# A change to a kernel

A Trainium2 kernel in raw Bass. Each change is traced through the code before it is run; then its result is given, and at the end why.

## The inputs

From the reference program:

~~~python
D_MODEL = 1024
BATCH = 1
SEQ = 256
DEPTH = 1
DEC_BATCH = 8
DEC_SEQ = 8
PAST_LEN = 2048
PAGE_SIZE = 128
HG_W = D_MODEL // 2
HG_DK = 128
HG_DV = 128
HG_H = HG_W // HG_DK
HG_CHUNK = 64
RW_W = D_MODEL - HG_W
RW_N = 64
RW_H = RW_W // RW_N
RW_DECAY_LORA = 64
RW_A_LORA = 64
RW_G_LORA = 128
HG_COLS = 2 * HG_H * HG_DK + 2 * HG_H * HG_DV
RW_COLS = 3 * RW_W + RW_DECAY_LORA + RW_A_LORA + RW_G_LORA
MIX_W = HG_H * HG_DV + RW_W
N_EXPERTS = 32
TOP_K = 4
D_FF = D_MODEL
SWIGLU_LIMIT = 7.0
SWIGLU_ALPHA = 1.702
MOE_BLOCK = 128
NORM_EPS = 1e-6
RW_GN_EPS = 64e-5
kernel_name = "hymba_style_hgrn2_rwkv7_moe_step"
F32 = jnp.float32
_drawn_inputs = setup_inputs
def setup_inputs(seed: int = 0) -> dict:
    key = jax.random.key(seed)
    keys = jax.random.split(key, 32)
    ks = iter([keys[j] for j in range(32)])
    def nrm(shape, s):
        return jax.random.normal(next(ks), shape, F32) * s
    L = DEPTH
    return {
        "x_prompt": nrm((BATCH, SEQ, D_MODEL), 1.0),
        "x_sample": nrm((DEC_BATCH, DEC_SEQ, D_MODEL), 1.0),
        "state_hgrn": nrm((L, DEC_BATCH, HG_H, HG_DK, HG_DV), 0.5),
        "state_rwkv": nrm((L, DEC_BATCH, RW_H, RW_N, RW_N), 0.2),
        "state_shift": nrm((L, DEC_BATCH, D_MODEL), 1.0),
        "norm_mix": 1.0 + nrm((L, D_MODEL), 0.05),
        "w_in": nrm((L, D_MODEL, HG_COLS + RW_COLS), D_MODEL ** -0.5),
        "lb_logits": nrm((L + 1, HG_H * HG_DK), 1.0),
        "hg_norm_w": 1.0 + nrm((L, HG_DV), 0.05),
        "rw_mu": jax.random.uniform(next(ks), (L, RW_COLS), F32, 0.0, 1.0),
        "rw_w0": nrm((L, RW_W), 0.5),
        "rw_w2": nrm((L, RW_DECAY_LORA, RW_W), 0.1),
        "rw_a0": nrm((L, RW_W), 0.1),
        "rw_a2": nrm((L, RW_A_LORA, RW_W), 0.1),
        "rw_g2": nrm((L, RW_G_LORA, RW_W), RW_G_LORA ** -0.5),
        "rw_k_k": 0.85 + nrm((L, RW_W), 0.05),
        "rw_k_a": 1.0 + nrm((L, RW_W), 0.05),
        "rw_r_k": nrm((L, RW_H, RW_N), 0.1),
        "rw_lnx_w": 1.0 + nrm((L, RW_W), 0.05),
        "rw_lnx_b": nrm((L, RW_W), 0.01),
        "w_out": nrm((L, MIX_W, D_MODEL), MIX_W ** -0.5),
        "norm_ffn": 1.0 + nrm((L, D_MODEL), 0.05),
        "w_router": nrm((L, D_MODEL, N_EXPERTS), D_MODEL ** -0.5),
        "b_router": nrm((L, N_EXPERTS), 0.01),
        "w_gate_up": nrm((L, N_EXPERTS, D_MODEL, 2 * D_FF), D_MODEL ** -0.5),
        "b_gate_up": nrm((L, N_EXPERTS, 2 * D_FF), 0.01),
        "w_down": nrm((L, N_EXPERTS, D_FF, D_MODEL), D_FF ** -0.5),
        "b_down": nrm((L, N_EXPERTS, D_MODEL), 0.01),
        "norm_final": 1.0 + nrm((D_MODEL,), 0.05),
    }
def setup_inputs(seed=0):
    import zlib
    import numpy as np
    out = dict(_drawn_inputs(seed))
    spreads = {}
    factors = {'rw_k_k': 3.363, 'b_gate_up': 8.0, 'b_down': 8.0}
    for name, (base, spread) in spreads.items():
        noise = np.random.default_rng([zlib.crc32(name.encode()), seed]).standard_normal(out[name].shape)
        drawn = base * np.exp(spread * noise) if base else spread * noise
        out[name] = __import__('jax').numpy.asarray(drawn.astype(out[name].dtype))
    for name, factor in factors.items():
        out[name] = (out[name] * factor).astype(out[name].dtype)
    return out
~~~

## The kernel

This version passes the check below. Parts that the changes do not touch are left out, as marked.

~~~python
import math
from contextlib import ExitStack
import concourse.bass as bass
from concourse import mybir
P = 128
F32 = mybir.dt.float32
F32R = mybir.dt.float32r
I32 = mybir.dt.int32
U32 = mybir.dt.uint32
ALU = mybir.AluOpType
ACT = mybir.ActivationFunctionType
AX = mybir.AxisListType
DM = 1024
KT = DM // P
# ... lines 15 to 22 left out
NE, TOPK, DFF = 32, 4, 1024
# ... lines 24 to 28 left out
NPAIR, NQUAD = NE // 2, NE // 4
NGU, NDN, NWS = 4, 2, 8
TORD = (2, 0, 1)
# ... lines 32 to 54 left out
def psum_units():
# ... lines 56 to 70 left out
    add("hT", KT, ended=False)
# ... lines 72 to 208 left out
    before, had = [], {}
# ... lines 210 to 214 left out
def build(nc, A, O):
    ctx = ExitStack()
    with ctx:
# ... lines 218 to 220 left out
        def S(name):
            if name not in sems:
                sems[name] = ctx.enter_context(nc.semaphore(name))
            return sems[name]
        def later(name, n, dt):
            return ctx.enter_context(nc.sbuf_tensor(name, [P, n], dt, side="right"))
        with nc.sbuf_tensor("hTb", [P, KT * NTP], F32, side="right") as hTb, \
# ... lines 228 to 231 left out
        later("y_pad", KT * NTP - 2048, F32)
# ... lines 233 to 237 left out
        def slot(i):
            return at(2048 * (i % NSLOT), 2048).rearrange("p (c n) -> p c n", c=KT)
# ... lines 240 to 327 left out
        sout = [t.rearrange("p (j k) -> p j k", j=4) for t in (mix[:, 0:512], mix[:, 512:1024], hTb[:, KT * NTP - 1024:KT * NTP - 512], hTb[:, KT * NTP - 512:KT * NTP])]
# ... lines 329 to 342 left out
        wr2 = w2a2[:, :].rearrange("p (c g e) -> p c g e", c=KT, g=2)
# ... lines 344 to 346 left out
        wr = sb("wr", [P, KT, NE])
# ... lines 348 to 374 left out
        yhi = hTb[:, KT * NTP - 1024:KT * NTP].rearrange("p (g d) -> p g d", g=2)
# ... lines 376 to 379 left out
        nf2 = sb("nf2", [P, KT])
# ... lines 381 to 574 left out
        def _(pe):
# ... lines 576 to 586 left out
            def turn_rows(tile_, c_):
                tn_ = 72 if tile_ == 2 else P
                last_ = nc.tensor.transpose(bank("hT", c_)[:, P * tile_:P * tile_ + tn_], h[0:tn_, tile_, P * c_:P * c_ + P],
# ... lines 590 to 608 left out
            def proj_part(n_, c0, c1):
                j, chunk, k = PROJ[n_]
                if c0 == 0:
# ... lines 612 to 614 left out
                for c in range(c0, c1):
                    if n_ == 0:
                        pe.wait_ge(S("hT_ready"), c + 1)
                    last_ = mm(b_[:, 0:nn], slot(chunk)[:, c, P * k:P * k + P], hT[:, c, 0:nn], start=(c == 0), stop=(c == KT - 1))
                if c1 == KT:
                    filled(last_, "proj")
            def proj(n0, n1):
                for n_ in range(n0, n1):
                    proj_part(n_, 0, KT)
# ... lines 624 to 775 left out
            def product(stage, i, lhs, rhs, rows, cols):
                k_ = upto(i - 1)
                b_ = [free(stage, k_), free(stage, k_ + 1)]
                for x_ in range(8):
                    for a_ in range(2):
                        for p_ in range(2):
                            r_, c_ = half(rows(a_, p_)), half(cols(a_, p_))
                            last_ = mm(b_[p_][c_, half(x_)], lhs[p_][r_, x_, :], rhs[p_][r_, x_, :], start=True, stop=True)
# ... lines 784 to 840 left out
            proj_part(24, 4, KT)
# ... lines 842 to 844 left out
            proj_part(25, 4, KT)
# ... lines 846 to 849 left out
            proj_part(26, 4, KT)
# ... lines 851 to 854 left out
            proj_part(27, 4, KT)
# ... lines 856 to 869 left out
            proj_part(28, 4, KT)
# ... lines 871 to 891 left out
            proj_part(29, 4, KT)
# ... lines 893 to 977 left out
            def out_part(x, c0, c1):
                tile_, half_ = XO[x]
                tn_, to_ = TN[tile_], TOFF[tile_]
                if c0 == 0:
# ... lines 982 to 984 left out
                if c1 == KT:
                    pe.wait_ge(S("x1_wo1_in"), 32)
                    pe.wait_ge(S("mix_rw"), TORD.index(tile_) + 1)
                for c_ in range(c0, c1):
                    lhs_ = hq[:, c_, to_:to_ + tn_] if c_ < 4 else yy[tile_][:, c_ - 4, :]
                    for h_ in ((0, 1) if tile_ == 2 else (half_,)):
                        o_ = bank("xo", x)[64 * h_:64 * h_ + 64, :] if tile_ == 2 else bank("xo", x)[:, :]
                        last_ = mm(o_, lhs_, wo[c_ // 4][:, c_ % 4, 512 * h_:512 * h_ + 512],
                                   start=(c_ == 0), stop=(c_ == KT - 1))
                if c1 == KT:
                    filled(last_, "xo")
            def centered(n_):
                tile_ = TORD[n_]
# ... lines 998 to 1003 left out
            def variance(n_):
                tile_ = TORD[n_]
# ... lines 1006 to 1008 left out
            def turn(x):
# ... lines 1010 to 1013 left out
                for c_ in range(8 if tile_ == 2 else 4):
                    last_ = nc.tensor.transpose(b_[:, tn_ * c_:tn_ * c_ + tn_], h[0:tn_, tile_, 512 * w_ + P * c_:512 * w_ + P * c_ + P],
                                                ident[0:tn_, 0:tn_])
                filled(last_, "h2T")
            def logits(n_):
                tile_ = TORD[n_]
# ... lines 1020 to 1023 left out
                for c_ in range(KT):
                    h_ = c_ % 2
                    last_ = mm(b_[64 * h_:64 * h_ + 64, 0:tn_], wr2[:, c_].rearrange("p g e -> p (g e)"), hT[:, c_, to_:to_ + tn_],
                               start=(c_ < 2), stop=(c_ >= 6))
                filled(last_, "logit")
            def fold(n_):
                tn_ = TN[TORD[n_]]
# ... lines 1031 to 1034 left out
            def ranks(u_):
                b_ = free("rank", u_)
                pe.wait_ge(S("msk_ready"), 2 + u_)
                for n_ in ((0, 1) if u_ == 0 else (2,)):
                    tile_ = TORD[n_]
                    tn_, o_ = TN[tile_], slice(NE * tile_, NE * tile_ + NE)
                    for m_ in range(n_):
                        e_ = TORD[m_]
                        mm(b_[0:tn_, o_], ones[0:TN[e_], 0:tn_], msk[0:TN[e_], e_, :], start=(m_ == 0), stop=False)
                    last_ = mm(b_[0:tn_, o_], strict[0:tn_, 0:tn_], msk[0:tn_, tile_, :], start=(n_ == 0), stop=True)
                if u_:
                    for n_ in range(3):
                        tn_ = TN[TORD[n_]]
                        last_ = mm(b_[0:1, 96:96 + NE], ones[0:tn_, 0:1], msk[0:tn_, TORD[n_], :], start=(n_ == 0), stop=(n_ == 2))
# ... lines 1049 to 1097 left out
                                    last_ = mm(o_, vtok[r_, tile_, head(j_, p_)], Rk_[p_][r_, 4 * tile_ + j_, :],
                                               start=False, stop=True, skip_group_check=True)
                            if (j_, k_) == (3, 1):
                                if swap == 0:
                                    last_.then_inc(S("y_part"), 1)
                                else:
                                    filled(last_, "Y0")
            own_values(0)
            send(3)
            centered(0)
            pe.wait_ge(S("y_part"), 2)
            own_values(1)
            chain(1)
            variance(0)
            out_part(1, 0, 2)
            chain(2)
            out_part(1, 2, 4)
            chain(3)
            centered(1)
            out_part(2, 0, 4)
            variance(1)
            centered(2)
            pe.wait_ge(S("S_ready"), 4)
            b = free("pst", 0)
            for j in range(4):
                last = nc.tensor.transpose(b[0:64, P * j:P * j + P], sS[4][:, j, :], ident[:, :])
            filled(last, "pst")
            out_part(0, 0, KT)
            variance(2)
            out_part(1, 4, KT)
            out_part(2, 4, KT)
            turn(0)
            out_part(3, 0, 4)
            logits(0)
            turn(1)
            turn(2)
            out_part(4, 0, 4)
            fold(0)
            logits(1)
            out_part(3, 4, KT)
            fold(1)
            out_part(4, 4, KT)
            turn(3)
            ranks(0)
            turn(4)
            logits(2)
            bG, bU, bD, bGT, bUT, bX, bY = banks[0], banks[1], banks[2], banks[3], banks[4], banks[5], banks[6:8]
            def rows_of(tile_, c):
                return h[0:TN[tile_], tile_, 256 * (c // 2) + c % 2:256 * (c // 2) + 256:2]
            def gather_chunk(o, c, tiles, first):
                for tile_ in tiles:
                    last_ = mm(o, rows_of(tile_, c), sel[tile_][0:TN[tile_], :], start=(first and tile_ == TORD[0]),
                               stop=(tile_ == TORD[2]), skip_group_check=True)
                return last_
            def gather(q, part):
                pe.wait_ge(S("sel_ready"), q + 2)
                pe.wait_ge(S("xg_ready"), 4 * q + part)
                for x in range(2):
                    last_ = gather_chunk(bX[:, 256 * x:256 * x + 256], 2 * part + x, TORD, True)
                last_.then_inc(S("gathered"), 1)
            def arrived(*piece):
                k = PLACE[piece]
                pe.wait_ge(S(f"w{k % NWS}_in"), 16 * (k // NWS + 1))
                return wslot[k % NWS]
            def up_chunk(b0, b1, toks, w, c):
                for b_, o in ((b0, 0), (b1, DFF)):
                    for half in range(2):
                        o_ = 2 * DFF * (c % 2) + o + NCOL * half
                        last_ = mm(b_[64 * half:64 * half + 64, :], toks, w[:, o_:o_ + NCOL], start=(c == 0), stop=(c == KT - 1))
                return last_
            def up(e, c):
                w = arrived("up", e, c // 2)
                t0 = 256 * c + CAP * (e % 4)
                last_ = up_chunk(bG, bU, xg[e // 4 % 2][:, t0:t0 + CAP], w, c)
                if c % 2:
                    last_.then_inc(S("w_used"), 1)
            def turn_up(e):
                pe.wait_ge(S("gu_read"), 2 * (e + 1))
                if e:
                    pe.wait_ge(S("g1"), e)
                    pe.wait_ge(S("h1_ready"), e)
                else:
                    pe.wait_ge(S("xg_ready"), 4)
                for src, b_ in ((gs, bGT), (us_, bUT)):
                    for q in range(4):
                        last_ = nc.tensor.transpose(b_[:, P * q:P * q + P], src[:, q:NCOL:4], ident[:, :])
                    last_.then_inc(S("gu_turned"), 1)
            def down_part(ab, j, w, flip):
                for q in range(4):
                    lhs = h1[:, ab, P * q + 64 * j:P * q + 64 * j + 64]
                    for half in range(2):
                        o, r = DM * q + NCOL * half, 64 * (half ^ flip)
                        last_ = mm(bD[r:r + 64, :], lhs, w[:, o:o + NCOL], start=(j == 0 and q == 0), stop=(j == 1 and q == 3))
                return last_
            def down(e, j):
                w = arrived("down", e, j)
                down_part(e % 2, j, w, e % 2).then_inc(S("w_used"), 1)
            def turn_gates(p, n):
                pe.wait_ge(S("selg_ready"), n)
                if p:
                    pe.wait_ge(S("acc_added"), 5 * p)
                else:
                    pe.wait_ge(S("gateT_ready"), 1)
                for tile_ in range(3):
                    tn_ = TN[tile_]
                    last_ = nc.tensor.transpose(bY[0][:, TOFF[tile_]:TOFF[tile_] + tn_],
                                                selg[0:tn_, tile_, :, :].rearrange("p n s -> p (n s)"), ident[0:tn_, 0:tn_])
                last_.then_inc(S("selg_turned"), 1)
            def slot_gates(p):
                pe.wait_ge(S("selg_ready"), p + 1)
                if p:
                    pe.wait_ge(S("acc_added"), 5 * p)
                else:
                    pe.wait_ge(S("sout_ready"), 4)
                for tile_ in TORD:
                    tn_ = TN[tile_]
                    last_ = mm(bY[1][:, 0:2], selg[0:tn_, tile_, :, :].rearrange("p n s -> p (n s)"), gate[0:tn_, tile_, 2 * p:2 * p + 2],
                               start=(tile_ == TORD[0]), stop=(tile_ == TORD[2]))
                last_.then_inc(S("gates_turned"), 1)
            def split_rows(o, u, r, stop, gs_=None):
                tile_, half = OUT[u]
                for y_ in (yhir, ylor):
                    for g in gs_ or ((0, 1) if tile_ == 2 else (half,)):
                        last_ = mm(o[:, :], scatr[r[g], g, P * tile_:P * tile_ + P], y_[r[g], g, :], start=(y_ is yhir and g == half),
                                   stop=(stop and y_ is ylor), skip_group_check=True)
                return last_
            def whole_rows(o, u, l_, y_, r, start, stop):
                tile_, half = OUT[u]
                tn_ = TN[tile_]
                for g in ((0, 1) if tile_ == 2 else (half,)):
                    o_ = o[64 * g:64 * g + 64, :] if tile_ == 2 else o[:, :]
                    t0 = P * tile_ + (64 * g if tile_ == 2 else 0)
                    last_ = mm(o_, l_[r[g], g, t0:t0 + tn_], y_[r[g], g, :], start=start, stop=stop, skip_group_check=True)
                return last_
            both, even, odd = [slice(0, P)] * 2, [slice(0, 64), slice(64, P)], [slice(64, P), slice(0, 64)]
            def scatter(p, u):
                if u == 0:
                    pe.wait_ge(S("scat_ready"), p + 1)
                    pe.wait_ge(S("y_read"), 2 * p + 2)
                elif u > 1:
                    pe.wait_ge(S("acc_added"), 5 * p + u - 1)
                o = bY[u % 2]
                last_ = split_rows(o, u, both, p > 0)
                if p == 0:
                    tile_, half = OUT[u]
                    tn_, to_ = TN[tile_], TOFF[tile_]
                    for g in ((0, 1) if tile_ == 2 else (half,)):
                        o_ = o[64 * g:64 * g + 64, :] if tile_ == 2 else o[:, :]
                        last_ = mm(o_, gateT[:, to_:to_ + tn_], bdr[:, 512 * g:512 * g + 512], start=False, stop=True,
                                   skip_group_check=True)
                last_.then_inc(S("scattered"), 1)
            pe.wait_ge(S("sel_ready"), 1)
            for s, k in (("fold", 2), ("h2T", 5), ("xo", 6)):
                pe.wait_ge(S(f"{s}_ready"), k)
            def first_chunk(c):
                return banks[4 + c // 2][:, 256 * (c % 2):256 * (c % 2) + 256]
            for c in range(KT):
                gather_chunk(first_chunk(c), c, TORD[0:2], c % 2 == 0)
                if c == 0:
                    fold(2)
                if c == 4:
                    ranks(1)
            pe.wait_ge(S("brow_in"), 16)
            b = free("bias", 0)
            for q in range(4):
# ... lines 1263 to 1272 stand in the diff
                if q < 2:
                    pe.wait_ge(S("xg_ready"), 3 + q)
                else:
                    pe.wait_ge(S("sout_ready"), q - 1)
                for j_ in range(4):
                    last_ = nc.tensor.transpose(bY[q % 2][:, P * j_:P * j_ + P], s0d[q // 2][:, q % 2, j_].rearrange("p c v -> p (c v)"),
                                                ident[:, :])
                last_.then_inc(S("sout_turned"), 1)
            def gates_turned():
                pe.wait_ge(S("sout_ready"), 4)
                pe.wait_ge(S("gates_done"), 3)
                for tile_ in range(3):
                    tn_ = TN[tile_]
                    last_ = nc.tensor.transpose(bY[0][0:NE, TOFF[tile_]:TOFF[tile_] + tn_], gate[0:tn_, tile_, 0:NE], ident[0:tn_, 0:tn_])
                last_.then_inc(S("sout_turned"), 1)
            def up_chunks(e, c0, c1):
                q, part, p = e // 4, e % 4, (e - 3) // 2
                for c in range(c0, c1):
# ... lines 1291 to 1298 stand in the diff
                        if c == 0:
                            if e == 3:
                                pe.wait_ge(S("bdr_in"), 16)
# ... lines 1302 to 1309 stand in the diff
                if e:
                    pe.wait_ge(S("gu_read"), 2 * e)
                up_chunks(e, 0, KT)
                if e:
                    pe.wait_ge(S("h1_ready"), e)
                    pe.wait_ge(S("y_read"), e - 1)
                    for j in range(NDN):
                        down(e - 1, j)
                        if j == 0:
                            turn_up(e)
                else:
                    turn_up(e)
            for e in range(NE - 1):
                if e == 8:
                    pe.wait_ge(S("flag_ready"), 1)
                    over_ = pe.value_load(flagi[0:1, 0:1], min_val=0, max_val=1)
                expert(e)
            last_e, last_p = NE - 1, NPAIR - 1
            pe.wait_ge(S("gu_read"), 2 * last_e)
            up(last_e, 0)
            turn_gates(last_p - 1, last_p)
            up(last_e, 1)
            scatter(last_p - 1, 0)
            scatter(last_p - 1, 1)
            up(last_e, 2)
            scatter(last_p - 1, 2)
            scatter(last_p - 1, 3)
            up(last_e, 3)
            scatter(last_p - 1, 4)
            slot_gates(last_p)
            pe.wait_ge(S("h1_ready"), last_e)
            pe.wait_ge(S("y_read"), last_e - 1)
            for j in range(NDN):
                down(last_e - 1, j)
            with pe.If(over_ > 0):
                pe.wait_ge(S("y_read"), last_e)
                with pe.Fori(0, NBLK - 1) as n:
                    with pe.Fori(0, NE) as x:
                        i = n * NE + x
                        pe.wait_ge(S("over_step"), over(i, 1))
                        for c in range(KT):
                            for tile in (0, 1, 2):
                                tn = TN[tile]
                                last = mm(bX[:, CAP * c:CAP * c + CAP], rows_of(tile, c), sel[tile][0:tn, 0:CAP],
                                          start=(tile == 0), stop=(tile == 2), skip_group_check=True)
                        last.then_inc(S("over_step"), 1)
                        pe.wait_ge(S("over_step"), over(i, 3))
                        for c in range(KT):
                            if c % 2 == 0:
                                j = c // 2
                                pe.wait_ge(S(f"w{j}_in"), (2 * i + 25) * 16 if j < NDN else (i + 25) * 16)
                            last = up_chunk(bY[0], bY[1], xg[0][:, 256 * c:256 * c + CAP], wslot[c // 2], c)
                        last.then_inc(S("over_step"), 1)
                        pe.wait_ge(S("over_step"), over(i, 5))
                        for src, b_ in ((gs, bGT), (us_, bUT)):
                            for q in range(4):
                                last = nc.tensor.transpose(b_[:, P * q:P * q + P], src[:, q:NCOL:4], ident[:, :])
                        last.then_inc(S("over_step"), 1)
                        pe.wait_ge(S("over_step"), over(i, 11))
                        for j in range(NDN):
                            pe.wait_ge(S(f"w{j}_in"), (2 * i + 26) * 16)
                            down_part(0, j, wslot[j], 1)
                        for tile in range(3):
                            tn = TN[tile]
                            last = nc.tensor.transpose(bY[0][:, TOFF[tile]:TOFF[tile] + tn],
                                                       selg[0:tn, tile, 0:2, :].rearrange("p n s -> p (n s)"), ident[0:tn, 0:tn])
                        last.then_inc(S("over_step"), 1)
                        pe.wait_ge(S("over_step"), over(i, 13))
                        for u in (1, 2, 3, 4, 0):
                            last = whole_rows((bX, bGT, bUT, bY[0], bY[1])[u], u, scato, yhi, odd, True, True)
                        last.then_inc(S("over_step"), 1)
            pe.nop()
            ends = (bX, bY[0], bY[1], bG, bU)
            turn_gates(last_p, NPAIR + 1)
            for c in range(4, KT):
                up(last_e, c)
            pe.wait_ge(S("scat_ready"), NPAIR)
            pe.wait_ge(S("y_read"), last_e)
            pe.wait_ge(S("xg_ready"), NE)
            pe.wait_ge(S("gates_out"), NPAIR)
# ... lines 1390 to 1410 left out
        def _(act):
# ... lines 1412 to 1443 left out
            for n, (j, _, _) in enumerate(PROJ):
# ... lines 1445 to 1466 left out
                if n == 17:
                    act.wait_ge(S("raw_used"), 8)
                    act.wait_ge(S("hT_ready"), KT)
# ... lines 1470 to 1571 left out
            def square(n):
                tile = TORD[n]
                w = 4 * TN[tile]
                a(tiled(sqf, tile), wait_filled("yc", n)[:, 0:w], ACT.Square).then_inc(S("ysq"), 1)
            def deviation(n):
                tile = TORD[n]
                w = 4 * TN[tile]
                ready(a(tiled(sdf, tile), wait_filled("var", n)[:, 0:w], ACT.Sqrt, bias=epst[:, 1:2]), "var")
            def row_norm(n):
                tile = TORD[n]
# ... lines 1582 to 1586 left out
            def turned(x):
                tile, w = TURN[x]
                tn, to = TN[tile], TOFF[tile]
                n = 8 if tile == 2 else 4
                ready(cp(hT[:, 4 * w:4 * w + n, to:to + tn], wait_filled("h2T", x)[:, 0:n * tn].rearrange("p (c t) -> p c t", t=tn)),
                      "h2T")
            def logits_out(n):
                tn = TN[TORD[n]]
                ready(cp(lgT[n][:, 0:tn], wait_filled("logit", n)[:, 0:tn]), "logit")
            def tokens_out(n):
                act.wait_ge(S("gathered"), n + 1)
                b = banks[4 + n if n < 4 else 5]
                for x in range(2):
                    c = 2 * (n % 4) + x
                    ins = a(xg[n // 4 % 2][:, 256 * c:256 * c + 256], b[:, 256 * x:256 * x + 256], ACT.Copy, scale=nf2[:, c:c + 1])
                ins.then_inc(S("xg_ready"), 1)
            square(0)
            y_out(0)
            deviation(0)
            square(1)
            y_out(1)
            deviation(1)
            square(2)
            ready(cp(pout[:, :], wait_filled("pst", 0)[0:64, :]), "pst")
            deviation(2)
            row_norm(0)
            turned(0)
            row_norm(1)
            logits_out(0)
            turned(1)
            turned(2)
            logits_out(1)
            turned(3)
            row_norm(2)
            ready(cp(bgu[:, :], wait_filled("bias", 0)[:, :]), "bias")
            for n in range(4):
                tokens_out(n)
            act.wait_ge(S("notm_ready"), 3)
            for tile in range(3):
                tn = TN[tile]
                a(gat[0:tn, tile, 0:4], gat[0:tn, tile, 0:4], ACT.Exp, accum_out=gat[0:tn, tile, 4:5]).then_inc(S("top_exp"), 1)
            def sample_states(q):
                act.wait_ge(S("sout_turned"), q + 1)
                ready(cp(sout[q].rearrange("p j k -> p (j k)"), banks[6 + q % 2][:, :]), "sout")
            def up_out(e):
                act.wait_ge(S("w_used"), PLACE["up", e, NGU - 1] + 1)
                if e:
                    act.wait_ge(S("gu_turned"), 2 * e)
                else:
                    act.wait_ge(S("prompt_state_out"), 16)
                cp(gs, banks[0][:, :]).then_inc(S("gu_read"), 1)
                cp(us_, banks[1][:, :]).then_inc(S("gu_read"), 1)
            def sigmoid(e):
                act.wait_ge(S("gate_ready"), e + 1)
                a(banks[3][:, :], gg, ACT.Sigmoid, scale=ALPHA).then_inc(S("sig_ready"), 1)
            def down_out(e):
                act.wait_ge(S("w_used"), PLACE["down", e, NDN - 1] + 1)
                act.wait_ge(S("gates_out"), e // 2 + 1)
                if e > 1:
                    act.wait_ge(S("scattered"), 5 * (e // 2))
                else:
                    act.wait_ge(S("rwkv_out"), 128)
                g = e % 2
                for r, k in ((slice(0, 64), g), (slice(64, 128), 1 - g)):
                    ins = a(yhir[r, k, :], banks[2][r, :], ACT.Copy, scale=gc[r, g:g + 1])
                ins.then_inc(S("y_high"), 1)
            def gates_out(p):
                act.wait_ge(S("selg_turned"), p + 1)
                if p:
                    act.wait_ge(S("scattered"), 5 * p)
                b = banks[6]
                if p == 0:
                    a(scatr[:, 0, NT:NT + 64], b[:, 0:64], ACT.Copy, scale=0.0)
                    a(scatr[:, 1, NT - 64:NT], b[:, 0:64], ACT.Copy, scale=0.0)
                cp(scatr[:, 0, 0:NT], b[:, 0:NT])
                for r in (0, 64):
                    cp(scatr[r:r + 64, 1, 0:NT - 64], b[64 - r:P - r, 0:NT - 64])
                    ins = cp(scatr[r:r + 64, 1, NT:NT + 64], b[64 - r:P - r, NT - 64:NT])
                ins.then_inc(S("scat_ready"), 1)
            def expert(e):
# ... lines 1667 to 1683 stand in the diff
                    act.wait_ge(S("flag_ready"), 1)
                    over_ = act.value_load(flagi[0:1, 0:1], min_val=0, max_val=1)
                expert(e)
            down_out(NE - 2)
            with act.If(over_ > 0):
                act.wait_ge(S("scattered"), 5 * (NPAIR - 1))
                with act.Fori(0, NBLK - 1) as n:
                    with act.Fori(0, NE) as x:
                        i = n * NE + x
                        act.wait_ge(S("over_step"), over(i, 2))
                        for c in range(KT):
                            ins = a(xg[0][:, 256 * c:256 * c + CAP], banks[5][:, CAP * c:CAP * c + CAP], ACT.Copy, scale=nf2[:, c:c + 1])
                        ins.then_inc(S("over_step"), 1)
                        act.wait_ge(S("over_step"), over(i, 4))
                        cp(gs, banks[6][:, :])
                        cp(us_, banks[7][:, :]).then_inc(S("over_step"), 1)
                        act.wait_ge(S("over_step"), over(i, 8))
                        a(banks[3][:, :], gg, ACT.Sigmoid, scale=ALPHA).then_inc(S("over_step"), 1)
                        act.wait_ge(S("over_step"), over(i, 12))
                        cp(yhi[0:64, 1, :], banks[2][0:64, :])
                        cp(yhi[64:128, 0, :], banks[2][64:128, :])
                        cp(scato[0:64, 1, 0:NT - 64], banks[6][0:64, 0:NT - 64])
                        cp(scato[0:64, 1, NT:NT + 64], banks[6][0:64, NT - 64:NT])
                        cp(scato[64:128, 0, 0:NT], banks[6][64:128, 0:NT]).then_inc(S("over_step"), 1)
            act.nop()
            gates_out(NPAIR - 1)
            up_out(NE - 1)
            sigmoid(NE - 1)
            a(st[0:1, 12:13], st[0:1, 12:13], ACT.Sqrt)
            act.wait_ge(S("w_used"), len(PIECES))
            act.wait_ge(S("scattered"), 5 * NPAIR - 4)
            a(yhi[0:64, 1, :], banks[2][0:64, :], ACT.Copy, scale=gc[0:64, 1:2]).then_inc(S("y_read"), 1)
            def squares(tile, n, col):
                act.wait_ge(S("yres_done"), n)
                a(junk2[:, 0:accT[tile].shape[1]], accT[tile], ACT.Square, accum_out=st[:, col:col + 1]).then_inc(S("ssq"), 1)
            def root(dst, src):
                a(dst, src, ACT.Sqrt, scale=1.0 / DM, bias=epst[:, 0:1]).then_inc(S("rms"), 1)
            squares(2, 1, 8)
            act.wait_ge(S("ssq"), 7)
            squares(0, 3, 6)
            act.wait_ge(S("acc_summed"), 1)
            root(st[:, 9:10], banks[2][:, 0:1])
            act.wait_ge(S("ssq"), 8)
            root(st[:, 6:7], st[:, 6:7])
            squares(1, 5, 7)
            act.wait_ge(S("ssq"), 9)
            root(st[:, 7:8], st[:, 7:8])
        @block.vector
        def _(dve):
            v = nc.vector
            n = [0]
            def link(ins):
                n[0] += 1
                ins.then_inc(S("dve_chain"), 1)
                dve.wait_ge(S("dve_chain"), n[0])
            def signal(ins, name):
                ins.then_inc(S(name), 1)
            def wait_filled(stage, i):
                dve.wait_ge(S("unit_filled"), U(stage, i + 1))
                return bank(stage, i)
            v.memset(epst[:, 0:1], EPS)
            v.memset(epst[:, 1:2], GN_EPS)
            v.memset(st[:, :], 1.0).then_inc(S("params_ready"), 1)
            dve.wait_ge(S("ident_ready"), 1)
            dve.wait_ge(S("rms"), 1)
            link(v.reciprocal(st[:, 0:3], st[:, 0:3]))
            for tile in range(3):
                tn = 72 if tile == 2 else P
                signal(v.tensor_scalar(rdiag[0:tn, tile, 0:tn], ident[0:tn, 0:tn], st[0:tn, tile:tile + 1], None, ALU.mult), "start_ready")
            b = wait_filled("params", 0)
            v.tensor_copy(par[:, :], b[:, 0:NPAR]).then_inc(S("params_ready"), 1)
            v.tensor_copy(rrow, wait_filled("bc", 0)[:, 0:NTP]).then_inc(S("params_ready"), 1)
            dve.wait_ge(S("params_ready"), 3)
            for c in range(KT):
                b = wait_filled("hT", c)
                v.tensor_copy(hT[:, c, NT:NTP], b[:, NT:NTP])
                signal(v.scalar_tensor_tensor(out=hT[:, c, 0:NT], in0=b[:, 0:NT], scalar=pcol("nm", c), in1=rrow[:, 0:NT],
                                              op0=ALU.mult, op1=ALU.mult), "hT_ready")
            link(v.tensor_tensor(der[:, 0:4], par[:, 0:4], par[:, 4:8], ALU.subtract))
            v.tensor_scalar(der[:, 8:12], par[:, PR["ka"][0]:PR["ka"][0] + 4], -1.0, 1.0, ALU.mult, ALU.add)\
# ... lines 1764 to 2001 left out
            gains = par[:, PR["nf"][0]:PR["nf"][0] + KT]
# ... lines 2003 to 2042 left out
            def group_norm(n):
                tile = TORD[n]
# ... lines 2045 to 2062 left out
            def top_experts(n):
                tile = TORD[n]
# ... lines 2065 to 2080 left out
            def ranked(u):
                b = wait_filled("rank", u)
                dve.wait_ge(S("notm_ready"), 2 + u)
                for n in ((0, 1) if u == 0 else (2,)):
                    tile = TORD[n]
                    tn = TN[tile]
                    ins = v.tensor_tensor(rnk[0:tn, tile, 0:NE], notm[0:tn, tile, :], b[0:tn, NE * tile:NE * tile + NE], ALU.add)
                signal(ins, "rank_ready")
# ... lines 2089 to 2096 left out
            def select(q):
                dve.wait_ge(S("gathered"), 4 * q)
                signal(choose(q, TORD), "sel_ready")
# ... lines 2100 to 2149 left out
            dve.wait_ge(S("rank_ready"), 1)
            choose(0, TORD[0:2]).then_inc(S("sel_ready"), 1)
# ... lines 2152 to 2154 left out
            dve.wait_ge(S("rank_ready"), 2)
            signal(choose(0, TORD[2:]), "sel_ready")
            b = bank("rank", 1)
            v.tensor_reduce(flag[0:1, 0:1], b[0:1, 96:96 + NE], AX.X, ALU.max).then_inc(S("rank_ready"), 1)
            dve.wait_ge(S("rank_ready"), 3)
# ... lines 2160 to 2230 left out
            def expert(e):
# ... lines 2232 to 2239 left out
                if e % 4 == 0 and 0 < e // 4 < NQUAD - 1:
# ... lines 2241 to 2252 left out
            with dve.If(over_ > 0):
                dve.wait_ge(S("gathered"), NE)
# ... lines 2255 to 2322 left out
~~~

## The check

Each version is built for the chip and then run in the instruction-level simulator with its race detector on. The run must end, and the outputs must be finite and agree with the reference within bounds. A version can fail by a data race, a semaphore race, a deadlock, NaN or inf, wrong values, a read of memory that it has not written, or a refusal by the build. The simulator fills memory that was never written with NaN and refuses most reads of bytes that still belong to an earlier tile.

## Change 1, to the kernel above

~~~diff
--- before.py
+++ after.py
@@ -1263,10 +1263,12 @@
                 last = nc.tensor.transpose(b[:, P * q:P * q + P], brows[:, q:512:4], ident[:, :])
             filled(last, "bias")
             pe.wait_ge(S("sel_ready"), 2)
-            for c in range(KT):
-                last = gather_chunk(first_chunk(c), c, TORD[2:], False)
-                if c % 2:
-                    last.then_inc(S("gathered"), 1)
+            def gather_first(c0):
+                for c_ in (c0, c0 + 1):
+                    last_ = gather_chunk(first_chunk(c_), c_, TORD[2:], False)
+                last_.then_inc(S("gathered"), 1)
+            gather_first(0)
+            gather_first(2)
             for s, k in (("logit", 3), ("fold", 3), ("rank", 2), ("bias", 1), ("send", 4), ("yc", 3), ("var", 3)):
                 pe.wait_ge(S(f"{s}_ready"), k)
             def sample_states(q):
@@ -1291,8 +1293,10 @@
                     if part == 0 and c % 2 == 0:
                         pe.wait_ge(S("xg_ready"), 4 * q + c // 2 + 1)
                     up(e, c)
-                    if e == 0 and 1 <= c <= 4:
-                        sample_states(c - 1)
+                    if e == 0 and c in (1, 3):
+                        gather_first(c + 3)
+                    if e == 0 and c > 3:
+                        sample_states(c - 4)
                     if e == 2 and c == 0:
                         gates_turned()
                     if e % 2 and 1 < e < NE - 1:
@@ -1302,8 +1306,8 @@
                             turn_gates(p, p + 1)
                         if 2 <= c <= 6:
                             scatter(p, c - 2)
-                    if c == 7 and q + 1 < NQUAD:
-                        gather(q + 1, part)
+                    if 0 < e < NE - 3 and c == (2 if part == 0 else 7):
+                        gather((e + 3) // 4, (e + 3) % 4)
                     if c == 7 and e % 2:
                         slot_gates((e - 1) // 2)
             def expert(e):
@@ -1667,17 +1671,20 @@
                 if e > 1:
                     down_out(e - 2)
                 if e == 0:
-                    for q in range(4):
+                    for q in range(3):
                         sample_states(q)
+                    up_out(0)
+                    sample_states(3)
                 if e == 2:
                     act.wait_ge(S("sout_turned"), 5)
                     ready(cp(gateT, banks[6][0:NE, 0:NT]), "gateT")
                 if e % 2 and e > 1:
                     gates_out((e - 3) // 2)
-                if e + 4 < NE:
-                    tokens_out(e + 4)
+                if 0 < e < NE - 3:
+                    tokens_out(e + 3)
+                if 0 < e < NE - 1:
+                    up_out(e)
                 if e < NE - 1:
-                    up_out(e)
                     sigmoid(e)
             for e in range(NE):
                 if e == 8:
~~~

### Trace

1. The hunks in order.
 - PE, first gather: the loop over `KT` chunks becomes `gather_first(c0)`, called for 0 and 2 (banks 4 and 5). `gathered` is raised once per pair.
 - PE, `up_chunks`, e = 0: `gather_first(4)` follows c = 1 and `gather_first(6)` follows c = 3 (banks 6 and 7). `sample_states` moves from c = 1..4 to c = 4..7.
 - PE, later gathers: from (q+1, part) at c = 7 of experts 0..27 to ((e+3)//4, (e+3)%4) for e = 1..28, at c = 2 when e%4 == 0, else c = 7. This touches bank 5, `sel`, `xg_ready` and `gathered`.
 - ACT, `expert`: `up_out(0)` moves before `sample_states(3)`, `tokens_out(e+4)` becomes `tokens_out(e+3)` for e = 1..28, and `up_out(e)` runs for e = 1..30.

2. First gather, PSUM bits. `first_chunk(c)` is `banks[4 + c // 2]`. The opening pass over `TORD[0:2]` covers all eight chunks with `start` only for even c, so one start per bank. The late pass has first=False and adds. Could another write to banks 6 or 7 now fall between the two passes? Between them PE issues `up(0, 0..3)` into `bG, bU` (banks 0 and 1) and the first two late pairs into banks 4 and 5. `sample_states`, the next writer of 6 and 7, now begins at c = 4, after both late pairs. The fold, rank and bias units already lay between the passes. The Trainium skill's PSUM page says that a `first_mm` clears only its own bank, so the starts in banks 0 and 1 leave the pending sums alone.

3. `gathered` and `xg_ready` at e = 0. ACT's `tokens_out(n)` waits `gathered` >= n+1 and reads bank 4+n. PE: `gathered` = 2, then c = 0 waits `xg_ready` 1 and c = 2 waits 2, both available. After c = 1 `gathered` = 3, after c = 3 it is 4. c = 4 waits `xg_ready` 3 and c = 6 waits 4. Each producer is issued before the wait that needs it. ACT's four `tokens_out` come before its `notm_ready` wait, so that wait cannot block them.

4. `sample_states` on banks 6 and 7. q = 0 at c = 4 waits `xg_ready` 3, meaning `tokens_out(2)` has read bank 6. q = 1 at c = 5 waits 4, meaning bank 7 is read. q = 2 at c = 6 waits `sout_ready` 1 and q = 3 at c = 7 waits 2. ACT copies q = 0, 1, 2 on `sout_turned` 1, 2, 3. No two engines meet in these banks.

5. Does `up_out(0)` before `sample_states(3)` close a cycle? It waits `w_used` for the last up piece of expert 0, raised by `up(0, 7)`. In PE order that follows `sample_states(2)`, which needs only `sout_ready` 1. PE's `sample_states(3)` follows `up(0, 7)` and needs `sout_ready` 2, given before `up_out(0)`. The other wait, `prompt_state_out` 16, concerns a DMA of the prompt state; its issuing lines are left out. ACT then waits `sout_turned` 4, raised before PE's `turn_up(0)`, which needs `gu_read` 2, already given. No cycle.

6. Does the earlier write of `gs` and `us_` hit bytes still in use? PE's `sample_states(3)` reads `s0d[1][:, 1]` and may still be running when ACT writes `gs`. Formerly `sout_turned` 4 came first. The definitions of `gs`, `us_` and `s0d` are left out, so the overlap cannot be excluded by a printed line. What is printed: `sout[2]` and `sout[3]` lie in the tail of `hTb`, the bytes of `yhi`, and `sout[0]`, `sout[1]` in `mix`. `up_out(0)` carries its own guard for a neighbour, `prompt_state_out`. This stays as the open risk.

7. Consumers of `sout_ready` 4. `slot_gates(0)` at e = 1, c = 7 writes bank 7 after `sout_ready` 4. `gates_turned` at e = 2, c = 0 writes bank 6 after the same count. `down_out(0)`, at ACT expert 2, waits `rwkv_out` 128 before `yhir` is written. These hold as the copy is merely later.

8. Later gathers by hand. e = 1: gather(1, 0), waits `sel_ready` 3 and `xg_ready` 4. Bank 5 was read by `tokens_out(1)`, so it is free; `gathered` = 5. ACT at e = 1 runs `tokens_out(4)`, which waits 5. e = 2 and 3 give (1, 1) and (1, 2), `gathered` 6 and 7. e = 4 gives (1, 3) at c = 2, waiting `xg_ready` 7 from ACT's expert 3, and `gathered` = 8. `up_chunks` at e = 4 waits 5, 6, 7, 8 at c = 0, 2, 4, 6. Count 8 comes from `tokens_out(7)` in ACT's expert 4, and its gather stands four chunks before the wait.

9. Can ACT reach `tokens_out(7)` while PE stands at e = 4, c = 6? Ahead of it are `sigmoid(3)` (`gate_ready` 4, from `turn_up(3)` in PE's expert 3) and `down_out(2)`. The latter needs `down(2, 1)` from PE's expert 3, `gates_out` 2 from `slot_gates(1)` at e = 3, and `scattered` 5 from e = 3, c = 2..6. All are before PE's e = 4. `up_out(4)`, which needs all of e = 4's up, comes after `tokens_out(7)`. No cycle.

10. Last trips. e = 28: (31//4, 31%4) = (7, 3) at c = 2, and `gathered` = 32. `tokens_out(31)` satisfies the c = 6 wait for 32 and the later wait for `NE`. Chunk groups number 4 + 28 = 32, none skipped or repeated. `up_out` runs for 0, then 1..30, then `NE - 1` at the end, once each.

11. `xg` double buffer. `tokens_out(8)` writes `xg[0]` in expert 5 after gather(2, 0) at e = 5, c = 7. The last read of quad 0's tokens is `up(3, 7)`. PE matmuls complete in program order, so `gathered` 9 covers it. At the other end, `tokens_out(7)` writes chunks 6 and 7 of `xg[1]` at e = 4, ahead of their read through `xg_ready` 8.

12. `select(q)` on DVE waits `gathered` 4q before it rewrites `sel`. For q = 2 that count now comes at PE's e = 4, c = 2 instead of e = 3, c = 7. Could DVE sit there while PE needs it? PE on the way passes `slot_gates(1)` (`acc_added` 5), `down(2)` and `turn_up(3)` (`h1_ready` 3, `g1` 3). The five additions must precede DVE's treatment of `turn_up(3)`, which PE issues after `slot_gates(1)`, so they belong no later than DVE's expert 3. The printed guard `if e % 4 == 0 and 0 < e // 4 < NQUAD - 1:` suggests the call inside expert 4; its body is left out. The result is next needed by gather(2, 0) at e = 5, c = 7, later than before.

13. The `select(1)` call is left out too. It needs `gathered` 4, after PE's c = 3. To get there PE needs unit counts, `xg_ready` 2 and the weight DMAs; the printed DVE lines give the rank results before that point. The weight DMAs' own guards are left out.

14. Bank 5 in the steady state: gather waits `xg_ready` 4q+part, exactly the number of token copies already made, so each copy has left the bank before PE writes again.

15. Weighing. Every printed count closes: 32 gathers, matching copies, no cycle between PE and ACT. The riskiest new access in print is the late pair into banks 6 and 7 during expert 0, closed by `sample_states(c - 4)` under `c > 3` with its `xg_ready` 3 + q wait. The unprinted risk is an alias of `gs` or `us_` with `s0d`, and DVE's place for `select`. The forecast is a pass.

Verdict before the run: it passes the check (chance of passing: 80 in 100).

### Result

The version failed with a data race.

~~~text
PsumBankConflict: PSUM bank conflict (core 0): PE WRITE(bank3) and the earlier DVE READ(bank3) both use PSUM bank 3, partitions 0-31, and nothing orders them: the earlier instruction is DVE instruction #351 and engine PE is only synchronized with DVE instructions through #350.
Prior Instruction I-8022 : DVE TensorReduce out=[dt.float32@flag_set:[[2, 1], [1, 1]]] in=[dt.float32@bank3_set+96:[[512, 1], [1, 32]]] op=AluOpType.max axis=AxisListType.X  update:S[rank_ready]++1
Current Instruction I-3172 :  PE Matmult wait:S[xg_ready]>=4 out=[dt.float32@bank3_set:[[512, 128], [1, 128]]] in=[dt.float32@ident_set:[[128, 128], [1, 128]], dt.float32@g2w_set:[[512, 128], [4, 128]]] start_tensor_calc=True stop_tensor_calc=True is_transpose=True tile_size=(128, 128) tile_position=(0, 0) 
~~~

## Trying a fix

PE's transpose I-3172 of `gs`, opening `turn_up(0)`, writes `bGT`, bank 3. DVE instruction #351, I-8022, is the `flag` reduce over columns 96 up of `bank("rank", 1)`; it raises `rank_ready` from 2 to 3. PE knows DVE only through #350, the choose that gives `sel_ready` 2; its `rank_ready` wait stops at 2. Formerly `gather(1, 0)` at e = 0, c = 7 waited `sel_ready` 3, given after #351, before `turn_up(0)`. The new condition `0 < e < NE - 3` moved it to expert 1, and the order went with it. PE must see `rank_ready` 3 before its first bank 3 transpose. The `else` branch, run only for e = 0, supplies that and keeps the new gather places. Later `turn_up` calls follow it; printed writes to other banks keep their own guards.

~~~diff
--- before.py
+++ after.py
@@ -1179,4 +1179,5 @@
                 else:
                     pe.wait_ge(S("xg_ready"), 4)
+                    pe.wait_ge(S("rank_ready"), 3)
                 for src, b_ in ((gs, bGT), (us_, bUT)):
                     for q in range(4):
~~~

Count 3 is raised by the reduce itself, so its read of bank 3 ends before the transpose starts. DVE issues the reduce straight after `sel_ready` 2, with no wait on later PE work, so no cycle arises. The remaining risk is another order that `sel_ready` 3 used to carry for left-out DVE lines, or the place of `select` in expert 4. Neither shows in print, so a pass is likely. Chance of passing: 85 in 100.

The patched version passed the check.

The pass confirms that `rank_ready` 3 orders the reduce before `turn_up(0)`; the patched version was not run on a chip. It cures the fault with no more order than needed, and the moved gathers and the `up_out` placement stay. The call that gives `sel_ready` 3 is left out, but its place after the reduce follows from what is printed: the message has PE ordered through #350, the `choose` just before the reduce, and PE's highest `sel_ready` wait up to there is for 2.

## Why change 1 failed

The deciding rule is the message's own: two engines that use one PSUM bank in the same 32-partition quadrant, here partitions 0-31, need an order between them. Before the change the `sel_ready` 3 wait of `gather(1, 0)` gave it indirectly: two printed `choose` calls give counts 1 and 2, and the third, likely from `select(1)`, comes behind the reduce in DVE's order.

By the Trainium skill's PSUM page, simultaneous access raises `PSUM_COLLISION` and can give the reader wrong data. Whether the reduce would still be running after eight `up` chunks on a chip is not run, so harm there is unclear.

The trace in hindsight. No step visited `turn_up(0)` as a writer of bank 3. Step 5 named it only for `gu_read`. Step 8 recorded that `gather(1, 0)` at e = 1 waits `sel_ready` 3, but never asked what PE does between that wait's old place, e = 0, c = 7, and its new one.

Listing the DVE reads after `sel_ready` 2 would have shown the `tensor_reduce` on `bank("rank", 1)`, with PE's own wait on that stage stopping at `("rank", 2)`. Step 13 looked at DVE's order, but did not ask whether PE waits for the third `rank_ready` count. Step 15's counts do close, but closed counts do not order two accesses to one bank. Its claim that "The riskiest new access in print is the late pair into banks 6 and 7" and its forecast of a pass were false.

The suspicion of step 6, `gs` against `s0d`, was not the fault: the patched version leaves that order unchanged and passed. The recounts of 32 gathers and of the `xg_ready` values hold.

To carry over. When a change moves a block that contains a wait, list every instruction on that engine between the old and the new place, and check that whatever each one reads or writes is still ordered after the other engines' earlier conflicting accesses, in PSUM by bank and quadrant, including side reads such as a flag reduce.
